# A change to a kernel

A Trainium2 kernel in Tile. Each change is traced through the code before it is run; then its result is given, and at the end why.

## The inputs

From the reference program:

~~~python
D_MODEL = 1024
BATCH = 1
SEQ = 1024
DEPTH = 1
D_RNN = 1024
N_LRU_BLOCKS = 16
LRU_BLOCK = D_RNN // N_LRU_BLOCKS
CONV_WIDTH = 4
LRU_C = 8.0
ATTN_GROUPS = ((128, 1), (512, 4), (2048, 16))
N_GROUPS = len(ATTN_GROUPS)
HEADS_PER_GROUP = 4
HEAD_DIM = 128
ATTN_WIDTH = N_GROUPS * HEADS_PER_GROUP * HEAD_DIM
ATTN_OUT_WIDTH = HEADS_PER_GROUP * HEAD_DIM
ROPE_DIM = HEAD_DIM // 4
ROPE_THETA = 500000.0
Q_BLOCK = 128
N_BRANCHES = 2
D_FF = ((8 * D_MODEL // 3 + 255) // 256) * 256
IN_WIDTH = 2 * D_RNN + 3 * ATTN_WIDTH + N_BRANCHES * D_MODEL
EPS = 1e-6
NEG = -1e30
kernel_name = "hawk_dilated_attn_hybrid_block"
_drawn_inputs = setup_inputs
def setup_inputs(seed: int = 0) -> dict:
    key = jax.random.key(seed)
    ks = jax.random.split(key, 24)
    f32 = jnp.float32
    def nrm(k, shape, fan_in):
        return jax.random.normal(k, shape, f32) * (fan_in ** -0.5)
    def gain(k):
        return 1.0 + 0.02 * jax.random.normal(k, (DEPTH, D_MODEL), f32)
    x = jax.random.normal(ks[0], (BATCH, SEQ, D_MODEL), f32)
    offset = jax.random.randint(ks[1], (BATCH, 1), 0, 4096, dtype=jnp.int32)
    positions = offset + jnp.arange(SEQ, dtype=jnp.int32)[None, :]
    u = jax.random.uniform(ks[2], (DEPTH, D_RNN), f32, 0.9, 0.999)
    a_base = u ** (1.0 / LRU_C)
    lru_lambda = jnp.log(a_base) - jnp.log1p(-a_base)
    return {
        "x": x,
        "positions": positions,
        "pre_mix_norm": gain(ks[3]),
        "w_in": nrm(ks[4], (DEPTH, D_MODEL, IN_WIDTH), D_MODEL),
        "conv_w": nrm(ks[5], (DEPTH, CONV_WIDTH, D_RNN), CONV_WIDTH),
        "conv_b": 0.01 * jax.random.normal(ks[6], (DEPTH, D_RNN), f32),
        "w_rg": nrm(ks[7], (DEPTH, N_LRU_BLOCKS, LRU_BLOCK, LRU_BLOCK), LRU_BLOCK),
        "b_rg": 0.01 * jax.random.normal(ks[8], (DEPTH, D_RNN), f32),
        "w_ig": nrm(ks[9], (DEPTH, N_LRU_BLOCKS, LRU_BLOCK, LRU_BLOCK), LRU_BLOCK),
        "b_ig": 0.01 * jax.random.normal(ks[10], (DEPTH, D_RNN), f32),
        "lru_lambda": lru_lambda,
        "w_lru_proj": nrm(ks[11], (DEPTH, D_RNN, D_MODEL), D_RNN),
        "w_attn_proj": nrm(ks[12], (DEPTH, ATTN_OUT_WIDTH, D_MODEL), ATTN_OUT_WIDTH),
        "w_out": nrm(ks[13], (DEPTH, D_MODEL, D_MODEL), D_MODEL),
        "post_mix_norm": gain(ks[14]),
        "pre_ffn_norm": gain(ks[15]),
        "w_ffn_gate": nrm(ks[16], (DEPTH, D_MODEL, D_FF), D_MODEL),
        "w_ffn_up": nrm(ks[17], (DEPTH, D_MODEL, D_FF), D_MODEL),
        "w_ffn_down": nrm(ks[18], (DEPTH, D_FF, D_MODEL), D_FF),
        "post_ffn_norm": gain(ks[19]),
    }
def setup_inputs(seed=0):
    import zlib
    import numpy as np
    out = dict(_drawn_inputs(seed))
    spreads = {}
    factors = {'b_rg': 8.0,
     'b_ig': 8.0,
     'post_mix_norm': 3.489,
     'pre_ffn_norm': 3.426,
     'post_ffn_norm': 4.918}
    for name, (base, spread) in spreads.items():
        noise = np.random.default_rng([zlib.crc32(name.encode()), seed]).standard_normal(out[name].shape)
        drawn = base * np.exp(spread * noise) if base else spread * noise
        out[name] = __import__('jax').numpy.asarray(drawn.astype(out[name].dtype))
    for name, factor in factors.items():
        out[name] = (out[name] * factor).astype(out[name].dtype)
    return out
~~~

## The kernel

This version passes the check below. Parts that the changes do not touch are left out, as marked.

~~~python
import math
from contextlib import ExitStack, contextmanager
import concourse.bass as bass
import concourse.tile as tile
from concourse import mybir
from concourse._compat import with_exitstack
F32 = mybir.dt.float32
F32R = mybir.dt.float32r
I32 = mybir.dt.int32
AF = mybir.ActivationFunctionType
OP = mybir.AluOpType
PSUM = bass.MemoryType.PSUM
DRAM = bass.MemoryType.DRAM
S = 1024
D = 1024
KT = D // 128
NT = S // 128
NH = 4
NG = 3
DFF = 2816
NF = DFF // 128
EPS = 1e-6
NEG = -1e30
LRU_C = 8.0
QSCALE = 128 ** -0.5
WARM = 16
PRE = 4
PRE1 = 2
W4 = 2
P1B = 2
HB = (0, 1, 10, 19)
STEPS = tuple((s.split()[0], int(s.split()[1])) for s in "s0 0,e0 2,s1 2,e1 3,st 3,s2 3,e2 5,w2 6,mg 5,w1 6,v0 7,m0 8,a0 8,a1 8,w0 10,a2 11,a3 12,a4 14,a5 14".split(","))
STEPS0 = tuple((s.split()[0], int(s.split()[1])) for s in "s0 -3,e0 -3,s1 -2,e1 -2,st 0,s2 -1,e2 -1,mg 1,w2 1,w1 1,m0 4,w0 5,v0 -1,a0 4,a1 4,a2 5,a3 8,a4 8,a5 8".split(","))
EP0 = 178
EARLYA = ((188, (-3,)),)
EARLYW = ((185, 0), (189, 1))
UT = 2
EARLYP = {6: (0,), 7: (1,)}
ORDER = [(s[0], int(s[1])) for s in "t6 h1 p2 p3 x5 h0 t7 x6 x4 h2 x7 h3".split()]
# ... lines 40 to 43 left out
V_CB, V_BR, V_BI, V_LAM, V_CW, V_GP, V_END = 0, 8, 16, 24, 32, 64, 72
C_ID, C_M, C_M2, C_INV, C_SGN, C_END = 0, 128, 384, 512, 513, 514
def two_pi_parts():
    import numpy as np
    c1 = np.floor(2 * np.pi * 2 ** 9) / 2 ** 9
    c2 = np.floor((2 * np.pi - c1) * 2 ** 22) / 2 ** 22
    c3 = 2 * np.pi - c1 - c2
    return float(c1), float(c2), float(c3)
@with_exitstack
def block(ctx, tc, a, out):
    nc = tc.nc
    V, A, G, T = nc.vector, nc.scalar, nc.gpsimd, nc.tensor
    const = ctx.enter_context(tc.tile_pool(name="const", bufs=1))
    sm = ctx.enter_context(tc.tile_pool(name="sm", bufs=2))
    wctx = ExitStack()
    wp = wctx.enter_context(tc.tile_pool(name="wp", bufs=3, reuse_waits="tile"))
    vctx = ExitStack()
    vp = vctx.enter_context(tc.tile_pool(name="vp", bufs=2, reuse_waits="tile"))
    xctx = ExitStack()
    xf = xctx.enter_context(tc.tile_pool(name="xf", bufs=1, reuse_waits="tile"))
    rctx = ExitStack()
    w0p = rctx.enter_context(tc.tile_pool(name="w0p", bufs=2, reuse_waits="tile"))
    sctx = ExitStack()
    sp = sctx.enter_context(tc.tile_pool(name="sp", bufs=1, reuse_waits="tile"))
    bp = None
    hctx = ExitStack()
    hp = hctx.enter_context(tc.tile_pool(name="hp", bufs=4, side="right", reuse_waits="tile"))
    pp = ctx.enter_context(tc.tile_pool(name="pp", bufs=8, space=PSUM))
    dp = ctx.enter_context(tc.tile_pool(name="dp", bufs=1, space=DRAM))
    def b4(name, dt=F32, shape=(128, 1024)):
        return bp.tile(list(shape), dt, name=name, tag="b4")
    def ps(name="ps"):
        return pp.tile([128, 512], F32, name=name, tag="ps")
    def f(t):
        return t.bitcast(F32)
    def split(src, hi, lo, he=None, le=None):
        if he is G:
            G.tensor_scalar(hi, src, 1.0, 0.0, op0=OP.mult, op1=OP.add)
        else:
            A.activation(hi, src, AF.Copy)
        (le or V).tensor_sub(lo, src, f(hi))
    last_ld = [None]
    def load(dst, src):
        if last_ld[0] is None:
            last_ld[0] = nc.sync.dma_start(dst, src)
        else:
            with tc.issue_after(last_ld[0].ins):
                last_ld[0] = nc.sync.dma_start(dst, src)
    def wraw(name="wraw", shape=(128, 1024)):
        return wp.tile(list(shape), F32, name=name, tag="wraw", bufs=2)
    def load_split(src, hi, lo, he=None, le=None, raw=None):
        raw = raw or wraw()
        load(raw, src)
        split(raw, hi, lo, he, le)
    def wunit(src, n=1024, he=None, le=None, raw=None):
        hi = wp.tile([128, n], F32R, name="whi", tag="whi")
        lo = wp.tile([128, n], F32R, name="wlo", tag="wlo")
        load_split(src, hi, lo, he, le, raw and raw("wr"))
        return hi, lo
    def h_tiles(name):
        ts = [hp.tile([128, 4, 1024], F32R, name=f"{name}{u}", tag="h16") for u in range(2)]
        return ts, [ts[k // 4][:, k % 4, :] for k in range(KT)]
    def mm3(o, terms, first=True, last=True):
        n = len(terms)
        for i, (lh, ll, rh, rl) in enumerate(terms):
            T.matmul(o, lh, rh, start=(first and i == 0), stop=False)
            T.matmul(o, lh, rl, start=False, stop=False)
            T.matmul(o, ll, rh, start=False, stop=(last and i == n - 1))
    def gain_bc(ap, name, eng=None, mk=None):
        t = (mk or b4)(name)
        (eng.dma_start if eng else load)(t, bass.AP(tensor=ap.tensor, offset=ap.offset, ap=[[0, 128], [1, D]]))
        return t
    warm = sm.tile([128, 1], F32, name="warm", bufs=1)
    V.memset(warm, 1.0)
    A.activation(warm, warm, AF.Sqrt)
    epsc = sp.tile([128, 1], F32, name="epsc")
    V.memset(epsc, EPS)
    gneg, gpos = (sp.tile([128, 8], F32, name=n) for n in ("gneg", "gpos"))
    wz = sp.tile([128, 640], F32R, name="wz")
    V.memset(f(wz), 0.0)
    ones = sp.tile([128, 128], F32, name="ones")
    V.memset(ones, 1.0)
    pw = ps("pw")
    def keep_warm(n):
        for i in range(n):
            T.matmul(pw, wz[:, 0:128], wz[:, 128:640], start=True, stop=True)
    keep_warm(WARM)
    A.dma_start(gpos, a["vecs"][:, V_GP:V_END])
    cst = const.tile([128, C_END], F32, name="cst")
    A.dma_start(cst, a["consts"])
    vec = const.tile([128, V_GP], F32, name="vec")
# ... lines 135 to 138 left out
    def vcol(base, i):
        return vec[:, base + i:base + i + 1]
    last_act = [None]
    last_dve = [None]
    last_rb = [None]
    def rstd_of(ss):
        v = sm.tile([128, 1], F32, name="rv", bufs=4)
        V.tensor_scalar(v, ss, 1.0 / D, EPS, op0=OP.mult, op1=OP.add)
        s = sm.tile([128, 1], F32, name="rs", bufs=4)
        last_act[0] = A.activation(s, v, AF.Sqrt)
        r = sm.tile([128, 1], F32, name="rr", bufs=4)
        V.reciprocal(r, s)
        q = sm.tile([128, 1], F32, name="rq", bufs=4)
        V.scalar_tensor_tensor(q, r, v, r, op0=OP.mult, op1=OP.mult)
        V.tensor_scalar(q, q, -0.5, 1.5, op0=OP.mult, op1=OP.add)
        o = sm.tile([128, 1], F32, name="ro", bufs=4)
        last_dve[0] = V.tensor_mul(o, r, q)
        return o
    def norm_rows(src, gain, xn=None):
        if xn is None:
            xn = b4("xn")
        ss = sm.tile([128, 1], F32, name="ss", bufs=4)
        A.activation(xn, src, AF.Square, accum_out=ss)
        V.scalar_tensor_tensor(xn, src, rstd_of(ss), gain, op0=OP.mult, op1=OP.mult)
        return xn
    def nat(t, g):
        if g == 0:
            return t
        if g == 1:
            return t.rearrange("p (n i r) -> p n r i", n=2, r=4)
        return t.rearrange("p (m j) -> p j m", j=8)
    def srt(t, g):
        if g == 0:
            return t
        if g == 1:
            return t.rearrange("p (n r i) -> p n r i", n=2, r=4)
        return t.rearrange("p (j m) -> p j m", j=8)
    def half_in(p, g):
        if g == 0:
            return p
        if g == 1:
            return p.rearrange("p (i r) -> p r i", r=4)
        return p.rearrange("p (m j) -> p j m", j=8)
    def half_out(t, g, u):
        if g < 2:
            v = t[:, 512 * u:512 * u + 512]
            return v if g == 0 else v.rearrange("p (r i) -> p r i", r=4)
        return t.rearrange("p (j m) -> p j m", j=8)[:, :, 64 * u:64 * u + 64]
    def w_terms(w, k_, xh, xl, u, base=0):
        wh, wl = w
        c = slice(512 * u, 512 * u + 512)
        return [(wh[:, base + 128 * k:base + 128 * k + 128], wl[:, base + 128 * k:base + 128 * k + 128],
                 xh[k][:, c], xl[k][:, c]) for k in range(k_)]
    class Quad:
        pool = up = X = None
        P1B, W4 = 2, 1
        NAMES = dict(P1="b11", P2="b21", P6="t2", P7="t3", P5="t1", P3="b22", P4="t4")
        w = None
        def __init__(self, src, out, start=None, done=None):
            self.src, self.out, self.start, self.done = src, out, start, done
        def unit(self, src, names):
            hi = wp.tile([128, 1024], F32R, name="whi", tag="whi")
            lo = wp.tile([128, 1024], F32R, name="wlo", tag="wlo")
            split(src, hi, lo)
            for s, n in enumerate(names):
                c = slice(512 * s, 512 * s + 512)
                self.w[n] = hi[:, c], lo[:, c]
        def raw(self, s, name=None):
            if name:
                raw = Quad.pool.tile([128, 1024], F32, name=name)
            else:
                raw = wp.tile([128, 1024], F32, name="wraw", tag="wraw", bufs=2)
            load(raw, self.src[s])
            return raw
        def pre(self, name=None):
            self.w = {}
            self.unit(self.raw(0, name), ("P1", "P2"))
        def prep(self):
            r0, r1 = self.raw(0), self.raw(1)
            lo_, hi_ = slice(0, 512), slice(512, 1024)
            sa = Quad.pool.tile([128, 1024], F32, name="sa")
            sb = Quad.pool.tile([128, 1024], F32, name="sb")
            G.tensor_add(sb[:, lo_], r1[:, lo_], r1[:, hi_])
            G.tensor_sub(sa[:, lo_], sb[:, lo_], r0[:, lo_])
            G.tensor_sub(sa[:, hi_], r0[:, lo_], r1[:, lo_])
            G.tensor_sub(sb[:, hi_], r0[:, hi_], sa[:, lo_])
            if self.w is None:
                self.w = {}
                self.unit(r0, ("P1", "P2"))
            self.unit(sa, ("P6", "P7"))
            self.unit(sb, ("P5", "P3"))
            h4 = Quad.pool.tile([128, 512], F32R, name="w4h", bufs=Quad.W4)
            l4 = Quad.pool.tile([128, 512], F32R, name="w4l")
            split(r1[:, hi_], h4, l4)
            self.w["P4"] = h4, l4
        def mm(self, p):
            bank = ps("pq")
            wh, wl = self.w[p]
            xh, xl = Quad.X[self.NAMES[p]]
            mm3(bank, [(wh[:, 128 * k:128 * k + 128], wl[:, 128 * k:128 * k + 128],
                        xh[:, k, :], xl[:, k, :]) for k in range(4)])
            return bank
        def start_mm(self):
            self.b = self.mm("P1"), self.mm("P2")
        def keep(self):
            self.p1 = Quad.pool.tile([128, 512], F32, name="p1", bufs=Quad.P1B)
            A.activation(self.p1, self.b[0], AF.Copy)
        def head(self):
            self.start_mm()
            self.keep()
        def first(self):
            if self.start:
                self.start()
            self.out(0, 0, self.b[1], self.p1)
        def body(self):
            def plus(bank, x):
                y = Quad.up.tile([128, 512], F32, name="uw", bufs=3)
                V.tensor_add(y, bank, x)
                return y
            u2 = plus(self.mm("P6"), self.p1)
            yield
            w = plus(self.mm("P5"), u2)
            yield
            self.out(0, 1, self.mm("P3"), w)
            yield
            bank = self.mm("P7")
            self.out(1, 1, bank, w)
            v = plus(bank, u2)
            yield
            self.out(1, 0, self.mm("P4"), v)
# ... lines 269 to 271 left out
    def run_quads(quads, pre, tick=None):
        quads[0].prep()
        for j in range(pre):
            quads[j].first()
        for j, q in enumerate(quads):
            if j + 1 < len(quads):
                quads[j + 1].prep()
            for _ in q.body():
                if tick:
                    tick()
            if pre <= j + 1 < len(quads):
                quads[j + 1].head()
                if tick:
                    tick()
                quads[j + 1].first()
                if tick:
                    tick()
    rtd = dp.tile([NG, 2, 16, S], F32, name="rtd")
    lv = const.tile([128, 6, 8], F32, name="lv")
# ... lines 291 to 297 left out
        V.tensor_scalar(s2, e, 2.0, None, op0=OP.add)
# ... lines 299 to 304 left out
        V.scalar_tensor_tensor(ac, ac, 1.0, s_, op0=OP.add, op1=OP.mult)
        V.scalar_tensor_tensor(c8, ac, 2.0, y, op0=OP.mult, op1=OP.add)
        V.tensor_scalar(c8, c8, LRU_C, None, op0=OP.mult)
        V.tensor_scalar(nc8, c8, -1.0, None, op0=OP.mult)
    VT = {}
    vd = dp.tile([2, NG, S, 256], F32, name="vd")
    def v_block(pr, g, u):
        if g == 0:
            return vd[pr, g, 512 * u:512 * u + 512].rearrange("(p t) n -> p t n", t=4)
        if g == 1:
            return vd[pr, g, 512 * u:512 * u + 512].rearrange("(i r) n -> i r n", r=4)
        return vd[pr, g].rearrange("(i r) n -> i r n", r=8)[:, 4 * u:4 * u + 4]
    hth, hTh = h_tiles("hth")
    htl, hTl = h_tiles("htl")
    LO, HI = slice(0, 512), slice(512, 1024)
    def xq(name, shape=(128, 1024)):
        return xf.tile(list(shape), F32, name=name, tag="x", bufs=10)
    X = [xq("x", (128, 2, 512)) for _ in range(10)]
    xt = dict(zip(((1, 2), (1, 3), (2, 0), (2, 1), (0, 0), (0, 1), (1, 0), (1, 1), (0, 2), (0, 3)), X))
    x2 = [xt[2, j] for j in range(2)]
    def pair(ts, j, h):
        return ts[j // 2][:, 2 * (j % 2):2 * (j % 2) + 2, 512 * h:512 * h + 512]
    def x_load(h, j):
        load(xt[h, j], a["xT"][256 * j:256 * j + 256, 512 * h:512 * h + 512].rearrange("(k p) n -> p k n", p=128))
    W0, R0, XN = [], [], []
    def w0_load(j):
        R0.append(wraw() if j < 2 else w0p.tile([128, 1024], F32, name="w0r", tag="w0r"))
        load(R0[j], a["w_v0"][j])
    def w0_split(j):
        if j < 3:
            hi = wp.tile([128, 1024], F32R, name="whi", tag="whi")
            lo = wp.tile([128, 1024], F32R, name="wlo", tag="wlo")
        else:
            hi = sp.tile([128, 1024], F32R, name="w0h")
            lo = sp.tile([128, 1024], F32R, name="w0l")
        for k, c in enumerate((LO, HI)):
            gk = gpos[:, 2 * j + k:2 * j + k + 1]
            G.tensor_scalar(hi[:, c], R0[j][:, c], gk, 1.0, op0=OP.mult, op1=OP.mult)
            last_dve[0] = V.scalar_tensor_tensor(lo[:, c], R0[j][:, c], gk, f(hi[:, c]), op0=OP.mult, op1=OP.subtract)
        W0.append([t.rearrange("p (k n) -> p k n", n=512) for t in (hi, lo)])
    def put(h, j):
        hi = pair(hth, j, h)
        last_act[0] = A.activation(hi, xt[h, j], AF.Copy)
        last_dve[0] = V.tensor_sub(pair(htl, j, h), xt[h, j], f(hi))
    def row_load(t):
        XN.append(sp.tile([128, 1024], F32, name="xn", bufs=4))
        load(XN[t], a["x"][128 * t:128 * t + 128, :])
    def squares(t, ss):
        sq = sp.tile([128, 1024], F32, name="sq")
        last_act[0] = A.activation(sq, XN[t], AF.Square, accum_out=ss[:, t % 4:t % 4 + 1])
    def rates(ss):
        s = sp.tile([128, 4], F32, name="rs4", bufs=2)
        last_act[0] = A.activation(s, ss, AF.Sqrt, bias=epsc, scale=1.0 / D)
        r = sp.tile([128, 4], F32, name="rr4", bufs=2)
        V.reciprocal(r, s)
        e = sp.tile([128, 4], F32, name="re4", bufs=2)
# ... lines 361 to 364 left out
        dg = sp.tile([128, 4, 128], F32, name="dg")
        for t in range(4):
            last_dve[0] = V.tensor_scalar(dg[:, t], ident, e[:, t:t + 1], None, op0=OP.mult)
        rb = ps("prb")
        last_rb[0] = T.matmul(rb, ones, dg.rearrange("p t n -> p (t n)"), start=True, stop=True)
        return r, rb
    def normed(h, j, rb):
        for k in range(2):
            x = xt[h, j][:, k]
            V.scalar_tensor_tensor(x, x, gneg[:, 2 * j + k:2 * j + k + 1], rb, op0=OP.mult, op1=OP.mult)
    def v0_mm(bk, h, j):
        def mm(k, t, i):
            c = slice(512 * h + 128 * t, 512 * h + 128 * t + 128)
            x, w = ((hTh, 0), (hTh, 1), (hTl, 0))[i]
            T.matmul(bk[t], x[k][:, c], W0[j][w][:, k % 2], start=(k == 0 and i == 0), stop=(k == KT - 1 and i == 2))
        if j == 0 and h == 0:
            for i in range(3):
                for k in range(2):
                    for t in range(4):
                        mm(k, t, i)
        else:
            for k in range(2 * j, 2 * j + 2):
                for t in range(4):
                    for i in range(3):
                        mm(k, t, i)
    def v0_out(bk, h, r):
        vs = sp.tile([128, 4, 512], F32, name="vs0")
        for t in range(4):
            A.activation(vs[:, t, :], bk[t], AF.Copy, scale=r[:, t:t + 1])
        for pr in range(2):
            G.dma_start(v_block(pr, 0, h), vs[:, :, 256 * pr:256 * pr + 256])
    def x_diffs(j):
        b11, b12, b21, b22 = (xt[h, 2 * u + j] for u in range(2) for h in range(2))
        V.tensor_sub(b11, b12, b11)
        V.tensor_sub(x2[j], b22, b11)
        V.tensor_sub(b21, b21, x2[j])
        V.tensor_sub(b12, b22, b12)
# ... lines 402 to 414 left out
    ss = [sp.tile([128, 4], F32, name=f"ss{h}") for h in range(2)]
    for j in range(4):
        if j == 0:
            w0_split(j)
            with tc.issue_after(last_dve[0].ins):
                put(0, j)
        else:
            with tc.issue_after(last_dve[0].ins):
                put(0, j)
                w0_split(j)
        if j < 3:
            v0_mm(bk0, 0, j)
    for t in range(4):
        squares(t, ss[0])
    r0, rb = rates(ss[0])
    with tc.issue_after(last_rb[0].ins):
        v0_mm(bk0, 0, 3)
    for j in range(2):
# ... lines 433 to 441 left out
    v0_mm(bk1, 1, 0)
    r1, rb = rates(ss[1])
    with tc.issue_after(last_act[0].ins):
        v0_out(bk0, 0, r0)
    with tc.issue_after(last_rb[0].ins):
        v0_mm(bk1, 1, 1)
    v0_mm(bk1, 1, 2)
    v0_mm(bk1, 1, 3)
    with tc.issue_after(last_dve[0].ins):
        for j in range(4):
            normed(1, j, rb)
        for j in range(4):
            put(0, j)
    v0_out(bk1, 1, r1)
    sctx.close()
    tctx = ExitStack()
    tp = tctx.enter_context(tc.tile_pool(name="tp1", bufs=1, side="right", reuse_waits="tile"))
    X1 = {n: [tp.tile([128, 4, 512], F32R, name=f"{n}{s}1") for s in "hl"] for n in ("t1", "t3", "t4")}
    X1["b11"] = hth[0][:, :, LO], htl[0][:, :, LO]
    X1["t2"] = hth[0][:, :, HI], htl[0][:, :, HI]
    X1["b21"] = hth[1][:, :, LO], htl[1][:, :, LO]
    X1["b22"] = hth[1][:, :, HI], htl[1][:, :, HI]
    def x_split(n, src):
        for j in range(2):
            c = slice(2 * j, 2 * j + 2)
            A.activation(X1[n][0][:, c], src[j], AF.Copy)
            V.tensor_sub(X1[n][1][:, c], src[j], f(X1[n][0][:, c]))
    def x_sums(t, fl, x2c, X, names):
        c0 = slice(128 * t - 512, 128 * t - 384)
        c1 = slice(128 * t, 128 * t + 128)
        b11, b12 = fl[0][:, :, c0], fl[0][:, :, c1]
        b21, b22 = fl[1][:, :, c0], fl[1][:, :, c1]
        def put(n, src):
            if n in names:
                hi, lo = X[n][0][:, :, c0], X[n][1][:, :, c0]
                A.activation(hi, src, AF.Copy)
                V.tensor_sub(lo, src, f(hi))
        def diff(o, p, q):
            G.tensor_sub(o, p, q)
            return o
        put("t1", diff(b11, b12, b11))
        put("t2", diff(x2c, b22, b11))
        put("t4", diff(b21, b21, x2c))
        put("t3", diff(b12, b22, b12))
        put("b22", b22)
    def rope_tables():
        whole = [xq("rot") for _ in range(3)]
        pos_i, ang, nn, nh, tmp = (whole[i // 2][:, 384 * (i % 2):384 * (i % 2) + 384] for i in range(5))
        pos_i = pos_i.bitcast(I32)
        pos = a["positions"]
        A.dma_start(pos_i.rearrange("p (g n) -> p g n", g=NG),
                    bass.AP(tensor=pos.tensor, offset=pos.offset, ap=[[384, 8], [0, 16], [1, 384]]))
        V.tensor_copy(ang, pos_i)
        c1, c2, c3 = two_pi_parts()
        MAGIC = 1.5 * 2 ** 23
        V.tensor_scalar(ang, ang, cst[:, C_INV:C_INV + 1], None, op0=OP.mult)
        V.tensor_scalar(nn, ang, 1.0 / (2 * math.pi), MAGIC, op0=OP.mult, op1=OP.add)
        V.tensor_scalar(nn, nn, -MAGIC, None, op0=OP.add)
        V.tensor_scalar(nh, nn, 2.0 ** -11, MAGIC, op0=OP.mult, op1=OP.add)
        V.tensor_scalar(nh, nh, -MAGIC, 2.0 ** 11, op0=OP.add, op1=OP.mult)
        V.tensor_sub(tmp, nn, nh)
        for cc, parts in ((c1, (nh, tmp)), (c2, (nh, tmp)), (c3, (nn,))):
            for part in parts:
                V.scalar_tensor_tensor(ang, part, -cc, ang, op0=OP.mult, op1=OP.add)
        V.tensor_scalar(ang, ang, -math.pi, math.pi, op0=OP.max, op1=OP.min)
        V.scalar_tensor_tensor(tmp, ang, -1.0, ang, op0=OP.mult, op1=OP.min)
        V.tensor_scalar(tmp, tmp, math.pi / 2, None, op0=OP.add)
        A.activation(nn, ang, AF.Sin)
        A.activation(nh, tmp, AF.Sin)
        for s, src in ((0, nh), (1, nn)):
            for g in range(NG):
                G.dma_start(rtd[g, s].rearrange("f (b n) -> b f n", b=8), src[:, 128 * g:128 * g + 128])
    def v_mm(w, n):
        wh, wl = (t.rearrange("p (k n) -> p k n", n=256) for t in w)
        xh, xl = X1[n]
        bk = [ps("pv") for _ in range(2)]
        for q in range(4):
            mm3(bk[q // 2][:, 256 * (q % 2):256 * (q % 2) + 256],
                [(xh[:, k, 128 * q:128 * q + 128], xl[:, k, 128 * q:128 * q + 128], wh[:, k, :], wl[:, k, :])
                     for k in range(4)])
        return bk
    def v_split(src):
        hi = wp.tile([128, 1024], F32R, name="whi", tag="whi")
        lo = wp.tile([128, 1024], F32R, name="wlo", tag="wlo")
        A.activation(hi, src, AF.Copy)
        last_dve[0] = V.tensor_sub(lo, src, f(hi))
        return hi, lo
    def v_start(g):
        return [v_mm(wunit(a["w_v"][0, g - 1, u]), n) for u, n in enumerate(("b11", "b21"))]
    def v_raw(g):
        r = [None] * 5
        for n in (2, 3, 0, 4, 1):
            if g == 1:
                r[n] = xq("vr")
            elif n in (2, 3):
                r[n] = w0p.tile([128, 1024], F32, name="vr", tag="w0r")
            elif n == 1:
                r[n] = xq("vr")
            else:
                r[n] = wraw()
            if n < 4:
                load(r[n], a["w_v"][n // 2, g - 1, n % 2])
        return r
    def v_sums(r):
        a11, a12, a21, a22, s3 = r
        V.tensor_sub(s3, a11, a21)
        V.tensor_add(a21, a21, a22)
        V.tensor_sub(a11, a21, a11)
        last_dve[0] = V.tensor_sub(a12, a12, a11)
    def v_quad(g, b, nxt, r, late=()):
        def add2(name, bk, x, y=None):
            if y is None:
                y = xq(name)
            for n, c in enumerate((LO, HI)):
                V.tensor_add(y[:, c], bk[n], x[:, c])
            return y
        def out(pr, u, bk, x):
            t = vp.tile([128, 4, 256], F32, name="vs")
            add2(None, bk, x, t.rearrange("p q n -> p (q n)"))
            G.dma_start(vd[pr, g, 512 * u:512 * u + 512].rearrange("(q p) n -> p q n", p=128), t)
        a11, a12, a21, a22, s3 = r
        p1 = xq("vp1")
        for n, c in enumerate((LO, HI)):
            A.activation(p1[:, c], b[0][n], AF.Copy)
        out(0, 0, b[1], p1)
        late = list(late)
        def split_and(src):
            w = v_split(src)
            if late:
                late.pop(0)()
            return w
        u2 = add2("vu", v_mm(split_and(a11), "t2"), p1)
        w = add2("vw", v_mm(split_and(a21), "t1"), u2)
        out(0, 1, v_mm(split_and(a12), "b22"), w)
        bk = v_mm(v_split(s3), "t3")
        out(1, 1, bk, w)
        v = add2("vw", bk, u2)
        b2 = v_mm(v_split(a22), "t4")
        if nxt:
            nb = v_start(nxt)
        out(1, 0, b2, v)
        return nb if nxt else None
    b = v_start(2)
    r = v_raw(2)
    v_sums(r)
    x_diffs(0)
    x_diffs(1)
    x_split("t2", x2)
    put(1, 2)
    put(1, 3)
    def x_late(n, x):
        def go():
            with tc.issue_after(last_dve[0].ins):
                x_split(n, x)
        return go
    b = v_quad(2, b, 1, r, (x_late("t1", [xt[0, 0], xt[0, 1]]), x_late("t3", [xt[1, 0], xt[1, 1]]),
                            x_late("t4", [xt[0, 2], xt[0, 3]])))
    r = v_raw(1)
    v_sums(r)
    v_quad(1, b, None, r)
    rope_tables()
    kinds = {n: dp.tile([8, 128, S], F32, name=n + "d") for n in ("xr", "gr", "gl", "ga")}
    qkd = dp.tile([NG, NH, 2, 128, S], F32, name="qkd")
    ld = dp.tile([8, 128, S], F32, name="ld")
    def proj(w0, w1, fn, dst, g=0):
        def start():
            q.fb = [op1.tile([128, 1024], F32, name="fb", bufs=3) for _ in range(2)]
        def out(n, u, bank, add):
            t = q.fb[n]
            o = half_out(t, g, u)
            V.tensor_add(o, half_in(bank, g), half_in(add, g))
            if fn is not None:
                A.activation(o, o, fn)
        def done():
            for n in range(2):
                G.dma_start(dst[n], q.fb[n])
        q = Quad((w0, w1), out, start, done)
        return q
    def wpair(name, fn, i):
        k = {"xr": "w_xr", "gr": "w_gr", "gl": "w_g", "ga": "w_g"}[name]
        b = 2 * i + (8 if name == "ga" else 0)
        return proj(a[k][b], a[k][b + 1], fn, kinds[name][2 * i:2 * i + 2])
    q1 = []
    for i in range(4):
        q1 += [wpair("gr", AF.Gelu_apprx_tanh, i), wpair("xr", None, i)]
    for g in range(NG):
        for h in range(NH):
            q1.append(proj(a["w_q"][4 * g + h], a["w_k"][4 * g + h], None, qkd[g, h], g))
    for n in ("gl", "ga"):
        q1 += [wpair(n, AF.Sigmoid, i) for i in range(4)]
    Quad.X = X1
    def b2(name, dt=F32, shape=(128, 512)):
        return lp.tile(list(shape), dt, name=name, tag="b2")
    LW = {}
# ... lines 636 to 656 left out
    def lru_b(cb, u):
# ... lines 658 to 666 left out
        A.activation(at_, r, AF.Exp, scale=nc8[:, cb:cb + 1])
        A.activation(r, r, AF.Tanh, scale=c8[:, cb:cb + 1])
        A.activation(a2, at_, AF.Square)
        V.scalar_tensor_tensor(a2, a2, 1.0, r, op0=OP.add, op1=OP.mult)
# ... lines 671 to 677 left out
        V.tensor_tensor_scan(i, at_, i, 0.0, op0=OP.mult, op1=OP.add)
        if u == 0:
            c = LW[cb, "c"] = sm.tile([128, 1], F32, name="carry", bufs=4)
# ... lines 681 to 683 left out
    RT = {}
    def rotate_load(g, u):
        c = slice(512 * u, 512 * u + 512)
        t = RT[g, u] = [b2(n) for n in ("rq1", "rq2", "rcs", "rsn")]
        for i in range(2):
            load(t[i], qkd[g, :, :, 16 * i:16 * i + 16, c].rearrange("h s p n -> (h s) p n"))
        for i in range(2):
            load(t[2 + i], rtd[g, i, :, c].unsqueeze(0).broadcast_to([8, 16, 512]))
    def rotate(g, u):
        t1, t2, cs, sn = RT.pop((g, u))
        m1, m2 = b2("rm1"), b2("rm2")
        V.tensor_mul(m1, t2, sn)
        V.tensor_mul(m2, t1, sn)
        V.tensor_mul(t1, t1, cs)
        V.tensor_mul(t2, t2, cs)
        V.tensor_sub(t1, t1, m1)
        V.tensor_add(t2, t2, m2)
        c = slice(512 * u, 512 * u + 512)
        for i, t in enumerate((t1, t2)):
            G.dma_start(qkd[g, :, :, 16 * i:16 * i + 16, c].rearrange("h s p n -> (h s) p n"), t)
    def late_rates():
        with tc.issue_after(last_dve[0].ins):
            decay_rates()
# ... lines 707 to 715 left out
    clock = [0]
    def tick():
        clock[0] += 1
        for fn, args in todo.pop(clock[0], ()):
            fn(*args)
# ... lines 721 to 728 left out
    ap = actx.enter_context(tc.tile_pool(name="ap", bufs=2, reuse_waits="tile"))
    lp = lctx.enter_context(tc.tile_pool(name="lp", bufs=B2, reuse_waits="tile"))
    op1 = fctx.enter_context(tc.tile_pool(name="op1", bufs=1, side="right", reuse_waits="tile"))
    Quad.pool = Quad.up = fctx.enter_context(tc.tile_pool(name="qp", bufs=1, side="right", reuse_waits="tile"))
    QK = {}
    ep = None
    def fetch_qk(h, g):
        if (h, g) not in QK and h < NH:
            QK[h, g] = [ebuf("qk") for _ in range(2)]
            for s in range(2):
                load(QK[h, g][s], qkd[g, h, s])
    def ebuf(name):
        return ep.tile([128, 1024], F32, name=name, tag="e")
    PB = {}
    ST = {}
    def has_prev(g, tt):
        return (g == 0 and tt > 0) or (g == 1 and tt >= 4)
    def scores(h, g, i):
        fetch_qk(h, g)
        q, k = QK[h, g]
        if h not in ST:
            ST[h] = {"J": ap.tile([128, 2, 3, 8], F32, name="J")}
        if i == 0:
            ST[h]["mx", g] = ap.tile([128, 8], F32, name="mx", bufs=3)
            ST[h]["pb", g] = {}
        mx = ST[h]["mx", g]
        W = 128 if g == 2 else 256
# ... lines 756 to 782 left out
    def expo(h, g):
        J = ST[h]["J"]
        if g == 2:
            nm, dn = J[:, 0, 2, :], J[:, 1, 2, :]
        else:
            st = ap.tile([128, 2, 8], F32, name=f"st{g}")
# ... lines 789 to 801 left out
    def stats0(h):
        J = ST[h]["J"]
        p = ps("ptr")
        T.transpose(p[0:16, 0:128], ST[h][0].rearrange("p s t -> p (s t)"), ident)
        rw = ap.tile([16, 128], F32, name="rw", bufs=1)
        A.activation(rw, p[0:16, 0:128], AF.Copy)
        for s in range(2):
            A.dma_start(J[:, s, 0, :], rw[8 * s:8 * s + 8, :])
    def merge(h):
        J = ST[h]["J"]
        nM = ap.tile([128, 8], F32, name="nM")
        V.tensor_tensor(nM, J[:, 0, 0, :], J[:, 0, 1, :], op=OP.min)
        V.tensor_tensor(nM, nM, J[:, 0, 2, :], op=OP.min)
        e = ap.tile([128, 3, 8], F32, name="je")
        V.tensor_sub(e, nM[:, None, :].to_broadcast([128, 3, 8]), J[:, 0])
        A.activation(e, e, AF.Exp)
        w = ap.tile([128, 3, 8], F32, name="jw")
        V.tensor_mul(w, e, J[:, 1])
        z = ap.tile([128, 8], F32, name="jz")
# ... lines 821 to 824 left out
        rw = ap.tile([8, 128], F32, name="rwc", bufs=1)
        G.dma_start(rw, e[:, 0, :])
        c1 = ap.tile([128, 8], F32, name="cw1")
# ... lines 828 to 831 left out
    def merge0(h):
        p = ps("ptr")
        T.transpose(p[:, 0:8], ST[h]["c"][0], ident[0:8, 0:8])
        c0 = ap.tile([128, 8], F32, name="cw0")
        A.activation(c0, p[:, 0:8], AF.Copy)
        ST[h]["c"][0] = c0
    OT = {}
    def weigh(h, g):
        for tt in range(8):
            pbt = PB[h, g, tt]
            if g < 2 and not has_prev(g, tt):
                pbt = pbt[:, 128:]
            G.tensor_scalar(pbt, pbt, ST[h]["c"][g][:, tt:tt + 1], 1.0, op0=OP.mult, op1=OP.mult)
    def values(pr, g, u):
        if (pr, g, u) not in VT:
            VT[pr, g, u] = rbuf("vt", "r0" if g == 2 or (g == 1 and u) else "r2").rearrange("p (t n) -> p t n", n=256)
            load(VT[pr, g, u], v_block(pr, g, u))
        return VT[pr, g, u]
    def attend(h):
# ... lines 851 to 863 left out
        late = None
        for job in jobs + [None]:
            if job is not None:
# ... lines 867 to 871 left out
                pts = ptp.tile([128, 512], F32, name="pts")
# ... lines 873 to 896 left out
    def at(c, fn, *args):
        plan.setdefault(c, []).append((fn, args))
    def run(gen, n):
        for _ in range(n):
            next(gen, None)
    def after(c):
        for fn, args in plan.pop(c, ()):
            fn(*args)
    for h in range(NH):
        g = attend(h)
        steps = dict(
            s0=[(scores, h, 0, i) for i in range(4)] + [(fetch_qk, h, 1)], e0=[(expo, h, 0)],
            s1=[(scores, h, 1, i) for i in range(4)] + [(fetch_qk, h, 2)], e1=[(expo, h, 1)],
            st=[(stats0, h)], s2=[(scores, h, 2, i) for i in range(2)] + [(fetch_qk, h + 1, 0)],
            e2=[(expo, h, 2)], mg=[(merge, h)], w2=[(weigh, h, 2)], w1=[(weigh, h, 1)],
            m0=[(merge0, h)], w0=[(weigh, h, 0)], v0=[(values, h // 2, u, v) for u in (2, 1, 0) for v in range(2)])
        for n in range(6):
            steps[f"a{n}"] = [(run, g, 2 if n < 5 else 4)]
        for n, t in STEPS if h else STEPS0:
            for fn, *args in steps[n]:
                at(t + HB[h], fn, *args)
    for j in range(PRE1):
        q1[j].keep()
    def open_ep():
        nonlocal ep
        lctx.close()
        ep = ectx.enter_context(tc.tile_pool(name="ep", bufs=6, reuse_waits="tile"))
    todo.setdefault(EP0, []).append((open_ep, ()))
    YL = {}
    def yl_weights(nb):
        YL[nb] = wunit(a["w_lp"][nb])
# ... lines 928 to 931 left out
    run_quads(q1, PRE1, tick)
# ... lines 933 to 937 left out
    bp = bctx.enter_context(tc.tile_pool(name="bp", bufs=B4, reuse_waits="tile"))
    ptp = bctx.enter_context(tc.tile_pool(name="ptp", bufs=3, reuse_waits="tile"))
    hctx = ExitStack()
    rp = hctx.enter_context(tc.tile_pool(name="rp", bufs=1, side="right", reuse_waits="tile"))
    def rbuf(name, tag, dt=F32):
        return rp.tile([128, 1024], dt, name=name, tag=tag, bufs=4)
    lraw = [rbuf("lraw", "r0") for _ in range(4)]
    lTh = [rbuf("lTh", "r1", F32R) for _ in range(4)]
    lraw += [rbuf("lraw", "r2") for _ in range(4)]
    lTl = [rbuf("lTl", "r3", F32R) for _ in range(4)]
    lTh += [b4("lTh", F32R) for _ in range(4)]
    lTl += [b4("lTl", F32R) for _ in range(4)]
    m1d = dp.tile([KT, 128, S], F32, name="m1d")
    mixd = dp.tile([KT, 128, S], F32, name="mixd")
    x1d = dp.tile([S, D], F32, name="x1d")
    def yl_fetch(nb):
        if nb < KT:
            if nb not in YL:
                YL[nb] = wunit(a["w_lp"][nb])
            YL[nb] = YL[nb], b4("mix")
            load(YL[nb][1], kinds["gl"][nb])
    def yl_chain(nb, u, half):
        w, mx = YL[nb]
        c = slice(512 * u, 512 * u + 512)
        if half == 0:
            YL["p"] = ps("py")
        py = YL["p"]
        mm3(py, w_terms(w, KT, lTh, lTl, u)[4 * half:4 * half + 4], half == 0, half == 1)
        if half:
            V.tensor_mul(mx[:, c], py, mx[:, c])
            if u:
                G.dma_start(m1d[nb], mx)
# ... lines 970 to 999 left out
            py = ps("py")
# ... lines 1001 to 1008 left out
    xp_ = right.enter_context(tc.tile_pool(name="xp_", bufs=1, side="right", reuse_waits="tile"))
    XB = {n: [xp_.tile([128, 4, 512], F32R, name=f"{n}{s}") for s in "hl"] for n in ("b11", "b21")}
    h2ctx = ExitStack()
    h2p = h2ctx.enter_context(tc.tile_pool(name="h2p", bufs=1, side="right", reuse_waits="tile"))
    h2f = [h2p.tile([128, 4, 1024], F32, name=f"h2f{u}") for u in range(2)]
    wo = []
    G0 = 2
    def post_norm(bk, gain, resid, dst=None):
        y = b4("y")
        s2 = sm.tile([128, 2], F32, name="ss2", bufs=4)
        for n in range(2):
            A.activation(y[:, 512 * n:512 * n + 512], bk[n], AF.Square, accum_out=s2[:, n:n + 1])
        ss = sm.tile([128, 1], F32, name="ss", bufs=4)
# ... lines 1022 to 1032 left out
    XN = {}
    def e_post(t, bk):
        xt = ebuf("xt2")
        load(xt, a["x"][128 * t:128 * t + 128, :])
        y = post_norm(bk, gpm, xt)
        G.dma_start(x1d[128 * t:128 * t + 128, :], y)
        xn = None
        if t >= NT - 2:
            xn = wp.tile([128, 1024], F32, name="xnw", tag=("whi", "wlo")[t % 2])
        XN[t] = norm_rows(y, gpre, xn)
# ... lines 1043 to 1056 left out
    def mix_split(src, shape):
        hi = wp.tile(shape, F32R, name="mhi", tag="whi")
        lo = wp.tile(shape, F32R, name="mlo", tag="wlo")
        load_split(src, hi, lo, raw=wraw("mraw", shape))
        return hi, lo
    FO = {}
    def hidden(i):
        def start():
            FO[i] = op.tile([128, 4, 512], F32, name="fo", bufs=2)
        def gate(n, u, bank, add):
            g = FO[i][:, 2 * n + u, :]
            V.tensor_add(g, bank, add)
            A.activation(g, g, AF.Silu)
        def up(n, u, bank, add):
            g = FO[i][:, 2 * n + u, :]
            ut = op.tile([128, 512], F32, name="ut", bufs=UT)
            V.tensor_add(ut, bank, add)
            G.tensor_mul(g, g, ut)
        def sums():
            g = FO[i]
            s = op.tile([128, 3, 512], F32, name="fs", bufs=1)
            G.tensor_add(s[:, 0], g[:, 1], g[:, 3])
            G.tensor_sub(g[:, 1], g[:, 0], g[:, 1])
            G.tensor_sub(s[:, 1], s[:, 0], g[:, 0])
            G.tensor_sub(s[:, 2], g[:, 2], s[:, 1])
            G.dma_start(fd[i, :, 0:4], g)
            G.dma_start(fd[i, :, 4:7], s)
# ... lines 1084 to 1086 left out
    quads = [q for i in range(NF // 2) for q in hidden(i)]
    def pre(j):
        quads[j].pre((None, None, None, None)[j])
    banks = {t: [ps("pe"), ps("pe")] for t in range(G0)}
# ... lines 1091 to 1103 left out
    def mix_tile(t):
        return mix_split(mixd[:, :, 128 * t:128 * t + 128].rearrange("k p n -> p k n"), [128, KT, 128])
    nxt = [mix_tile(G0), mix_tile(G0 + 1)]
# ... lines 1107 to 1126 left out
    tp = left.enter_context(tc.tile_pool(name="tp", bufs=1, reuse_waits="tile"))
    fp = left.enter_context(tc.tile_pool(name="fp", bufs=1, reuse_waits="tile"))
    for n in ("t2", "t3", "t1", "b22", "t4"):
        XB[n] = [tp.tile([128, 4, 512], F32R, name=f"{n}{s}") for s in "hl"]
    Quad.pool, Quad.X, Quad.P1B, Quad.W4 = fp, XB, PRE, 2
    fd = dp.tile([NF // 2, 128, 7, 512], F32, name="fd")
    def x_cols(t):
        x2 = fp.tile([128, 512], F32, name="x2", bufs=2).rearrange("p (k n) -> p k n", k=4)
        x_sums(t, h2f, x2, XB, XB)
# ... lines 1136 to 1139 left out
    op = octx.enter_context(tc.tile_pool(name="op", bufs=1, side="right", reuse_waits="tile"))
    Quad.up = op
    run_quads(quads, PRE)
    LAST = 2
    LOOK = 2
    EARLY = 1
    NP = NF // 2
    GROUPS = [(0,)] + [(i, i + 1) for i in range(1, NP, 2)]
    def down(bk, t, i, w):
        ts = slice(128 * t, 128 * t + 128)
        ah, al, bh, bl = w
        o = bk[t]
        T.matmul(o, ah[:, ts], bh, start=(i == 0), stop=False)
        T.matmul(o, ah[:, ts], bl, start=False, stop=False)
        T.matmul(o, al[:, ts], bh, start=False, stop=(i == NP - 1))
    def four():
        return [ps("pd") for _ in range(4)]
    banks = four()
    for i in range(EARLY):
        raw = wp.tile([128, 1024], F32, name="wraw", tag="wraw", bufs=2)
        load(raw[:, LO], fd[i, :, 0])
        load(raw[:, HI], a["w_dn"][256 * i:256 * i + 128, LO])
        hi = wp.tile([128, 1024], F32R, name="whi", tag="whi")
        lo = wp.tile([128, 1024], F32R, name="wlo", tag="wlo")
# ... lines 1164 to 1170 left out
    yp = ctx.enter_context(tc.tile_pool(name="yp", bufs=1, reuse_waits="tile"))
    gl = ctx.enter_context(tc.tile_pool(name="gl", bufs=1, reuse_waits="tile"))
    ys = [[yp.tile([128, 1024], F32, name=f"y{u}{t}") for t in range(4)] for u in range(2)]
    gpf = yp.tile([128, 1024], F32, name="gpf")
    ya, yb = ys
    W = {}
    def w_down(g, odd, c):
        n = len(GROUPS[g])
        if (g, odd) not in W:
            W[g, odd] = gl.tile([128, n, 1024], F32, name="wd", tag=("we", "wo")[odd], bufs=len(GROUPS))
        r = 256 * GROUPS[g][0]
        load(W[g, odd][:, :, c], a["w_dn"][r:r + 256 * n, c].rearrange("(g o p) c -> o p g c", o=2, p=128)[odd])
    def fop(src, name, n):
        hi = gl.tile([128, n, 512], F32R, name=name + "h", tag=name + "h", bufs=LOOK + 1)
        lo = gl.tile([128, n, 512], F32R, name=name + "l", tag=name + "l", bufs=LOOK + 1)
        split(src, hi, lo)
        return hi, lo
    def operands(p, g):
        i, n = GROUPS[g][0], len(GROUPS[g])
        ar = gl.tile([128, n, 512], F32, name="ar", tag="ar", bufs=2)
# ... lines 1191 to 1209 left out
    def square(y, n):
        c = slice(512 * n, 512 * n + 512)
        q = gl.tile([128, 512], F32, name="sq", tag="sq", bufs=2)
        A.activation(q, y[:, c], AF.Square, accum_out=SS[id(y)][:, n:n + 1])
    def gained(u, t, n):
        c, co = (slice(512 * k, 512 * k + 512) for k in (n, n ^ u))
        G.tensor_mul(ys[u][t][:, c], ys[u][t][:, c], gpf[:, co])
    def scale(u, t):
        s2 = SS[id(ys[u][t])]
        ss = sm.tile([128, 1], F32, name="ss", bufs=4)
        V.tensor_add(ss, s2[:, 0:1], s2[:, 1:2])
        RS[u, t] = rstd_of(ss)
    def finish(u, t):
        y = ys[u][t]
        tk = slice(512 * u + 128 * t, 512 * u + 128 * t + 128)
        xt = x1r.pop(0)
        r = RS[u, t]
        for n in range(2):
            c = slice(512 * n, 512 * n + 512)
            co = slice(512 * (n ^ u), 512 * (n ^ u) + 512)
            V.scalar_tensor_tensor(y[:, c], y[:, c], r, xt[:, co], op0=OP.mult, op1=OP.add)
            (nc.sync, A)[n].dma_start(out[tk, co], y[:, c])
    x1r = []
    def load_x1(q):
        x = gl.tile([128, 2, 1024], F32, name="x1r", tag="we", bufs=len(GROUPS))
        load(x, x1d[256 * q:256 * q + 256, :].rearrange("(g p) c -> p g c", p=128))
        x1r.extend(x[:, k] for k in range(2))
    SS, RS = {}, {}
    for y in ya + yb:
        SS[id(y)] = yp.tile([128, 2], F32, name="ssg", bufs=8)
# ... lines 1240 to 1264 left out
    BLOCK = {"P1": 0, "P2": 2, "P3": 6, "P6": 5, "P7": 1, "P5": 4, "P4": 3}
    steps = [(p, g) for p in BLOCK for g in range(EARLY if p == "P1" else 0, len(GROUPS))]
    ops = {}
    def fetch(n):
        if n < len(steps):
            ops[steps[n]] = operands(*steps[n])
# ... lines 1271 to 1300 left out
def _lay_out(i):
# ... lines 1302 to 1304 left out
    def nblocks(w):
        k, n = w.shape
        return np.ascontiguousarray(
            w.reshape(k // 128, 128, n // 128, 128).transpose(2, 1, 0, 3).reshape(n // 128, 128, k))
    def cols(v):
        return v.reshape(8, 128).T
    def token_orders(p):
        g1 = p.reshape(2, 128, 4).transpose(0, 2, 1)
        g2 = p.reshape(128, 8).T
        return np.ascontiguousarray(np.stack([v.reshape(8, 128) for v in (p, g1, g2)], axis=1))
# ... lines 1315 to 1352 left out
    c[:, C_INV] = np.tile(inv, 8)
    c[:, C_SGN] = np.tile(np.repeat(np.array([-1.0, 1.0], f32), 16), 4)
    o["consts"] = c
    return o
def INV_FREQ(np):
    return np.array([1, 0.440366596, 0.193922743, 0.0853971019, 0.0376060307, 0.0165604409, 0.00729266461, 0.00321144611, 0.00141421356, 0.000622772437, 0.000274248188, 0.000120769735, 5.31829573e-05, 2.34199997e-05, 1.03133852e-05, 4.54167048e-06], np.float32)
def kernel(**inputs):
# ... lines 1360 to 1366 left out
    for name, v in _lay_out(inputs).items():
        arrays[f"in_{name}"] = v
        args[name] = nc.dram_tensor(f"in_{name}", v.shape, _mybir.dt.from_np(v.dtype), kind="ExternalInput").ap()
    out = nc.dram_tensor("out", (S, D), _mybir.dt.float32, kind="ExternalOutput").ap()
# ... lines 1371 to 1375 left out
~~~

## The check

Each version is built for the chip and then run in the instruction-level simulator with its race detector on. The run must end, and the outputs must be finite and agree with the reference within bounds. A version can fail by a data race, a semaphore race, a deadlock, NaN or inf, wrong values, a read of memory that it has not written, or a refusal by the build. The simulator fills memory that was never written with NaN and refuses most reads of bytes that still belong to an earlier tile. Tile gives a tile its slot at its first write; tiles of one tag take their slots in the order in which the code first writes them, while other ready work may be reordered; a deadlock over slots is found when the kernel is built.

## Change 1, to the kernel above

~~~diff
--- before.py
+++ after.py
@@ -213,15 +213,16 @@
         def pre(self, name=None):
             self.w = {}
             self.unit(self.raw(0, name), ("P1", "P2"))
-        def prep(self):
+        def prep(self, first=None):
             r0, r1 = self.raw(0), self.raw(1)
             lo_, hi_ = slice(0, 512), slice(512, 1024)
             sa = Quad.pool.tile([128, 1024], F32, name="sa")
             sb = Quad.pool.tile([128, 1024], F32, name="sb")
-            G.tensor_add(sb[:, lo_], r1[:, lo_], r1[:, hi_])
-            G.tensor_sub(sa[:, lo_], sb[:, lo_], r0[:, lo_])
-            G.tensor_sub(sa[:, hi_], r0[:, lo_], r1[:, lo_])
-            G.tensor_sub(sb[:, hi_], r0[:, hi_], sa[:, lo_])
+            E = first or G
+            E.tensor_add(sb[:, lo_], r1[:, lo_], r1[:, hi_])
+            E.tensor_sub(sa[:, lo_], sb[:, lo_], r0[:, lo_])
+            E.tensor_sub(sa[:, hi_], r0[:, lo_], r1[:, lo_])
+            E.tensor_sub(sb[:, hi_], r0[:, hi_], sa[:, lo_])
             if self.w is None:
                 self.w = {}
                 self.unit(r0, ("P1", "P2"))
@@ -269,8 +270,8 @@
             if self.done:
                 self.done()
             yield
-    def run_quads(quads, pre, tick=None):
-        quads[0].prep()
+    def run_quads(quads, pre, tick=None, first=None):
+        quads[0].prep(first)
         for j in range(pre):
             quads[j].first()
         for j, q in enumerate(quads):
@@ -320,7 +321,7 @@
     def xq(name, shape=(128, 1024)):
         return xf.tile(list(shape), F32, name=name, tag="x", bufs=10)
     X = [xq("x", (128, 2, 512)) for _ in range(10)]
-    xt = dict(zip(((1, 2), (1, 3), (2, 0), (2, 1), (0, 0), (0, 1), (1, 0), (1, 1), (0, 2), (0, 3)), X))
+    xt = dict(zip(((0, 0), (0, 1), (1, 2), (1, 3), (2, 0), (2, 1), (1, 0), (1, 1), (0, 2), (0, 3)), X))
     x2 = [xt[2, j] for j in range(2)]
     def pair(ts, j, h):
         return ts[j // 2][:, 2 * (j % 2):2 * (j % 2) + 2, 512 * h:512 * h + 512]
@@ -393,12 +394,11 @@
             A.activation(vs[:, t, :], bk[t], AF.Copy, scale=r[:, t:t + 1])
         for pr in range(2):
             G.dma_start(v_block(pr, 0, h), vs[:, :, 256 * pr:256 * pr + 256])
-    def x_diffs(j):
-        b11, b12, b21, b22 = (xt[h, 2 * u + j] for u in range(2) for h in range(2))
-        V.tensor_sub(b11, b12, b11)
-        V.tensor_sub(x2[j], b22, b11)
-        V.tensor_sub(b21, b21, x2[j])
-        V.tensor_sub(b12, b22, b12)
+    def x_diff(n):
+        for j in range(2):
+            b11, b12, b21, b22 = (xt[h, 2 * u + j] for u in range(2) for h in range(2))
+            o, p, q = dict(t1=(b11, b12, b11), t2=(x2[j], b22, b11), t4=(b21, b21, x2[j]), t3=(b12, b22, b12))[n]
+            last_dve[0] = V.tensor_sub(o, p, q)
     for j in range(4):
         x_load(0, j)
         w0_load(j)
@@ -465,7 +465,7 @@
         for j in range(2):
             c = slice(2 * j, 2 * j + 2)
             A.activation(X1[n][0][:, c], src[j], AF.Copy)
-            V.tensor_sub(X1[n][1][:, c], src[j], f(X1[n][0][:, c]))
+            last_dve[0] = V.tensor_sub(X1[n][1][:, c], src[j], f(X1[n][0][:, c]))
     def x_sums(t, fl, x2c, X, names):
         c0 = slice(128 * t - 512, 128 * t - 384)
         c1 = slice(128 * t, 128 * t + 128)
@@ -510,7 +510,7 @@
         A.activation(nh, tmp, AF.Sin)
         for s, src in ((0, nh), (1, nn)):
             for g in range(NG):
-                G.dma_start(rtd[g, s].rearrange("f (b n) -> b f n", b=8), src[:, 128 * g:128 * g + 128])
+                (A if s else nc.sync).dma_start(rtd[g, s].rearrange("f (b n) -> b f n", b=8), src[:, 128 * g:128 * g + 128])
     def v_mm(w, n):
         wh, wl = (t.rearrange("p (k n) -> p k n", n=256) for t in w)
         xh, xl = X1[n]
@@ -530,7 +530,7 @@
         return [v_mm(wunit(a["w_v"][0, g - 1, u]), n) for u, n in enumerate(("b11", "b21"))]
     def v_raw(g):
         r = [None] * 5
-        for n in (2, 3, 0, 4, 1):
+        for n in (2, 0, 3, 4, 1):
             if g == 1:
                 r[n] = xq("vr")
             elif n in (2, 3):
@@ -546,9 +546,10 @@
         a11, a12, a21, a22, s3 = r
         V.tensor_sub(s3, a11, a21)
         V.tensor_add(a21, a21, a22)
-        V.tensor_sub(a11, a21, a11)
-        last_dve[0] = V.tensor_sub(a12, a12, a11)
-    def v_quad(g, b, nxt, r, late=()):
+        last_dve[0] = V.tensor_sub(a11, a21, a11)
+    def v_sum4(r):
+        V.tensor_sub(r[1], r[1], r[0])
+    def v_quad(g, b, nxt, r, late=(), w1=None):
         def add2(name, bk, x, y=None):
             if y is None:
                 y = xq(name)
@@ -570,7 +571,7 @@
             if late:
                 late.pop(0)()
             return w
-        u2 = add2("vu", v_mm(split_and(a11), "t2"), p1)
+        u2 = add2("vu", v_mm(w1 or split_and(a11), "t2"), p1)
         w = add2("vw", v_mm(split_and(a21), "t1"), u2)
         out(0, 1, v_mm(split_and(a12), "b22"), w)
         bk = v_mm(v_split(s3), "t3")
@@ -583,23 +584,33 @@
         return nb if nxt else None
     b = v_start(2)
     r = v_raw(2)
-    v_sums(r)
-    x_diffs(0)
-    x_diffs(1)
-    x_split("t2", x2)
-    put(1, 2)
-    put(1, 3)
-    def x_late(n, x):
-        def go():
-            with tc.issue_after(last_dve[0].ins):
-                x_split(n, x)
-        return go
-    b = v_quad(2, b, 1, r, (x_late("t1", [xt[0, 0], xt[0, 1]]), x_late("t3", [xt[1, 0], xt[1, 1]]),
-                            x_late("t4", [xt[0, 2], xt[0, 3]])))
+    x_diff("t1")
+    x_diff("t2")
+    with tc.issue_after(last_dve[0].ins):
+        v_sums(r)
+    with tc.issue_after(last_dve[0].ins):
+        x_split("t2", x2)
+    with tc.issue_after(last_dve[0].ins):
+        w1 = v_split(r[0])
+    with tc.issue_after(last_dve[0].ins):
+        x_split("t1", [xt[0, 0], xt[0, 1]])
+        put(1, 2)
+        x_diff("t3")
+        put(1, 3)
+    def late_t3():
+        with tc.issue_after(last_dve[0].ins):
+            v_sum4(r2)
+            x_split("t3", [xt[1, 0], xt[1, 1]])
+    def late_t4():
+        x_diff("t4")
+        x_split("t4", [xt[0, 2], xt[0, 3]])
+    r2 = r
+    b = v_quad(2, b, 1, r, (late_t3, late_t4), w1)
     r = v_raw(1)
     v_sums(r)
+    v_sum4(r)
+    rope_tables()
     v_quad(1, b, None, r)
-    rope_tables()
     kinds = {n: dp.tile([8, 128, S], F32, name=n + "d") for n in ("xr", "gr", "gl", "ga")}
     qkd = dp.tile([NG, NH, 2, 128, S], F32, name="qkd")
     ld = dp.tile([8, 128, S], F32, name="ld")
@@ -929,7 +940,7 @@
         todo.setdefault(c, []).append((yl_weights, (nb,)))
     for n, (fn, args) in enumerate(EARLYA):
         todo.setdefault(fn, []).append((after, args))
-    run_quads(q1, PRE1, tick)
+    run_quads(q1, PRE1, tick, V)
     assert not todo
     fctx.close()
     tctx.close()
~~~

### Trace

1. Hunks in order.
- `prep(first)`: the four `sa`/`sb` sums run on `first or G`; `run_quads` hands `first` to `quads[0]`.
- `xt` keys are re-zipped onto the ten tiles of tag "x" (`bufs=10`).
- `x_diffs(j)` becomes `x_diff(n)`, one difference for both j.
- `x_split` records `last_dve`.
- The `rtd` stores move from `G` to `A` and `nc.sync`.
- `v_raw` order becomes (2, 0, 3, 4, 1); tags "x", "w0r", "wraw".
- `v_sums` loses the `a12` line to `v_sum4`; `v_quad` takes a ready split `w1` (tags "whi", "wlo", `bufs=3`).
- The driver is reordered, and `rope_tables()` (3 tiles of tag "x") moves ahead of `v_quad(1, ...)`.
- `run_quads(q1, PRE1, tick, V)`.

2. `prep` on VectorE. All operands are fp32 SBUF tiles of 128 partitions starting at partition 0, so both inputs start in one quadrant. The order `sb[lo]`, `sa[lo]`, `sa[hi]`, `sb[hi]` and the arithmetic are kept. The second `run_quads(quads, PRE)` passes `None` and stays on `G`.

3. `rtd` stores. Source and destination are both F32, so no cast needs the GpSimd queue. Each DMA writes 128 runs of 128 elements. `rotate_load` reads `rtd`, a pool tile, so Tile orders the read after the write whichever queue issues it.

4. Order of the in-place differences. Old: t1 `b11=b12-b11`, t2 `x2=b22-b11`, t4 `b21=b21-x2`, t3 `b12=b22-b12`. New traced order: t1, t2, t3, then t4 inside `late_t4`.
- t2 needs the new `b11`: `x_diff("t1")` precedes it.
- t3 overwrites `b12`, whose old value only t1 reads, and t1 is earlier.
- t4 reads `x2` and overwrites `xt[0,2]`, `xt[0,3]`; their splits by `put(0, j)` were traced long before.
- `put(1, 2)` and `put(1, 3)` only read `b22`.

5. Is every `X1` operand written before its matmul? With `w1` given, `split_and(a11)` is skipped, so two `split_and` calls meet two late functions.
- `v_mm(w1, "t2")` follows `x_split("t2", x2)`.
- `split_and(a21)` splits, then fires `late_t3`; "t1" was split in the driver.
- `late_t3` runs `v_sum4(r2)`: `r[1]-r[0]`, with `r[0]` already `a21-a11`. It is traced before `split_and(a12)`.
- That call fires `late_t4` ahead of `v_mm(..., "t4")`; "b22" comes from the two `put`s.
- For g=1, `v_sum4(r)` follows `v_sums(r)` directly.
The arithmetic equals the old one.

6. "whi"/"wlo" slots. `v_start(2)` takes two, `w1` the third; the split of `a21` reuses the first, released by the P1 matmuls, which depend on nothing later. "wraw" (2 slots) still sees `r[0]`, then `r[4]`; "w0r" sees `r[2]`, then `r[3]`.

7. Tag "x", sequence of first writes after the ten `X` tiles (index from 10):
- 10 `r[1]` of g=2; 11 `vp1`; 12 `vu`; 13 `vw` (w); 14 `vw` (v).
- g=1 `v_raw`: 15 `a21`, 16 `a11`, 17 `a22`, then 18 `a12` and 19 `s3` (the load of `a12` is written in `v_raw`, `s3` first in `v_sums`; in `tile()` order these two swap, which changes nothing below).
- New: 20, 21, 22 the rope tiles; 23 `vp1`; 24 `vu`; 25 w; 26 v.
- Old: 20 `vp1`; 21 `vu`; 22 w; 23 v; 24 to 26 rope.

8. Does the g=2 phase fit? Tile 10 needs one `X` tile released. `xt[0,0]` and `xt[0,1]` are last read by `x_split("t1")`, which needs no new "x" tile; this is why `v_sum4` left `v_sums`, whose VectorE ops are pinned earlier. Tile 11 takes the second. `xt[1,2]` is free after `put(1,2)` and t3, `xt[1,3]` after `put(1,3)`: room for 12 and 13. `v_sum4` in `late_t3` needs tile 10, which has its slot by then. `x2` is held until t4, which is traced inside `v_quad` and needs no new slot. No cycle here.

9. Does the g=1 phase fit? Count live tiles if any free slot may be taken. Tiles 15 to 19 hold five slots, rope three, `vp1` one, `vu` one: ten. At w (25), `a11` has been split (`v_split(a11)` feeds `vu`), `a21` too, `vp1` is released after `vu` is formed, and the rope tiles release after `rope_tables`' own chain. At v (26) `a12` and `s3` are split as well; `vu`, w, `a22` remain. There is room.

10. The stricter case: slots handed on in rotation, tile n waiting on tile n-10.
- 20 waits on 10 (released at `split_and(a12)` of g=2), 21 on 11, 22 on 12 (`vu`, last read by v of g=2).
- 23 waits on 13, 24 on 14: both released by g=2's `out` calls.
- 25 (w) waits on 15 = `a21`, last read by `split_and(a21)`, which feeds w itself.
- 26 (v) waits on 16 = `a11`, released early.
With the old order (2, 3, 0, ...) tile 16 would be `a22`, split after v is traced; the swap to (2, 0, 3, ...) removes that dependence. For the g=1 loads: 15 to 19 wait on `X[5..9]` = `xt[2,1]`, `xt[1,0]`, `xt[1,1]`, `xt[0,2]`, `xt[0,3]`, all released by `late_t3`/`late_t4`. For 10 to 14: `xt[0,0]`, `xt[0,1]`, `xt[1,2]`, `xt[1,3]`, `xt[2,0]`, matching step 8. That rotation takes the key order as the order of first writes; the lines 402 to 414 that load the tiles are left out.

11. Queue neighbours. Can a load that waits for a slot block the sync queue? `load` chains `issue_after`. The `r[1]` load waits on `x_split("t1")`, which needs the loads of `r[2]`, `r[0]`, `r[3]` through the pinned `v_sums`; all three are chained earlier. The g=1 loads follow those of `v_start(1)` and wait only on g=2 work. `A.dma_start(pos_i...)` waits on tile 10's release, which does not depend on it. Tile 23 (`vp1`, on ScalarE) is first written after the rope tiles, whose first writes need only `pos_i`, `cst` and slots.

12. The `issue_after` edges each point from a later traced instruction to an earlier one on VectorE, the same direction as the data edges. PSUM use per `v_mm` is two banks of tag "ps", in an unchanged sequence; no pool grows.

13. Weighing. No operand is illegal, the values are the same, and every read has an earlier writer. The riskiest new access is the first write of the three rope tiles inside the g=1 phase of tag "x", where a slot cycle would be a build-time deadlock. The count of ten in step 9 and `for n in (2, 0, 3, 4, 1):` close it. The version is expected to pass, with a slot deadlock as the residual risk.

Verdict before the run: it passes the check (chance of passing: 82 in 100).

### Result

The version passed the check.

## Why change 1 passed

A near version deadlocked:

~~~text
DeadlockException: Deadlock detected!
Tile x_127 (needed by I-629, InstTensorTensor from kernel.py::401) is waiting for a slot of tag 'x' (without tag= or offset=, a tile's tag is its name) of pool 'xf' (bufs=10); all of that tag's slots are held by vr_624, x_124, x_125, x_126, x_128, x_129, x_130, x_131, x_132, x_133.
If the tiles on a line above must be live at the same time, raise bufs= for their tag or give some of them another tag.
  line 1382, in kernel: with _tile.TileContext(nc) as tc:
~~~

From that version to this one:

~~~diff
--- before.py
+++ after.py
@@ -322,5 +322,5 @@
         return xf.tile(list(shape), F32, name=name, tag="x", bufs=10)
     X = [xq("x", (128, 2, 512)) for _ in range(10)]
-    xt = dict(zip(((1, 2), (1, 3), (2, 0), (2, 1), (0, 0), (0, 1), (1, 0), (1, 1), (0, 2), (0, 3)), X))
+    xt = dict(zip(((0, 0), (0, 1), (1, 2), (1, 3), (2, 0), (2, 1), (1, 0), (1, 1), (0, 2), (0, 3)), X))
     x2 = [xt[2, j] for j in range(2)]
     def pair(ts, j, h):
@@ -595,15 +595,15 @@
     with tc.issue_after(last_dve[0].ins):
         x_split("t1", [xt[0, 0], xt[0, 1]])
-        v_sum4(r)
         put(1, 2)
+        x_diff("t3")
         put(1, 3)
     def late_t3():
         with tc.issue_after(last_dve[0].ins):
-            x_diff("t3")
+            v_sum4(r2)
             x_split("t3", [xt[1, 0], xt[1, 1]])
     def late_t4():
-        with tc.issue_after(last_dve[0].ins):
-            x_diff("t4")
-            x_split("t4", [xt[0, 2], xt[0, 3]])
+        x_diff("t4")
+        x_split("t4", [xt[0, 2], xt[0, 3]])
+    r2 = r
     b = v_quad(2, b, 1, r, (late_t3, late_t4), w1)
     r = v_raw(1)
~~~

The tight spot is tag "x" (`bufs=10`) at `x_diff("t2")`. The check's rule decides it: a tile gets its slot at its first write, in code order. Eight `xt` tiles are loaded, `r[1] = xq("vr")` in `v_raw(2)` is the ninth, `x2[0]` the tenth, and `x2[1]` an eleventh that needs a release.

The message shows this state. `vr_624` and nine `x` tiles hold the slots, and `x_127`, the fourth of the ten `X` tiles and so `xt[2, 1]` by that version's keys, written by the `tensor_sub` in `x_diff`, waits.

The driver's `issue_after` chain starts at that write, so the VectorE reads in `x_split("t2")`, `x_split("t1")` and `put(1, 2)` cannot free a tile first. In the near version `late_t3` and `late_t4` were also pinned, to the splits of `a21` and `a12`, which both depend on that chain. No tile could be released.

In this version `late_t4` has no `issue_after`. Its j=0 half, `b21 - x2[0]` and then the split of `xt[0, 2]` into `X1["t4"]`, needs only `x2[0]` and no new "x" slot. It can run early, release `xt[0, 2]`, and let `x2[1]` in. `x_diff("t3")` is still pinned and `vr` is still released late, so neither helps; the re-zipped keys change neither the order of first writes nor any reader. Removing that pin alone was not run.

In the kernel before the change, the unpinned `x_diffs(0)` and `put(1, 2)` could release `xt[1, 2]`.

On a chip. No chip run of this version is shown, and a pass in the simulator leaves that open.

The trace in hindsight. The pass was reached by a wrong cause; the unpinned `late_t4` was never credited.
- Step 7: "first writes after the ten `X` tiles" is false; eight precede `r[1]`, and both `x2` follow it.
- Step 8: "Tile 10 needs one `X` tile released" is false; `r[1]` finds a free slot and `x2[1]` waits. Its claim that `x_split("t1")` needs no new "x" tile is false too: the VectorE half of that split is pinned behind the write of `x2[1]`, so it could not have made the room.
- Step 10: the rotation was a guess resting on left-out load lines; the message contradicts it, since `vr_624` and `x_124` hold slots together.
- Step 11: "The `r[1]` load waits on `x_split("t1")`" is false; it needs no "x" release. The wait of `A.dma_start(pos_i...)` on tile 10 rests on the rotation of step 10 and is unsupported.
- Step 13 named the rope tiles as riskiest; the pass settles that they fit, and the tight write was that of `x2[1]`, which neither the count of step 9 nor the `v_raw` order touches.

To carry over. When `issue_after` pins are added around a full tag, list its tiles by first write rather than by `tile()` call. For the first tile beyond `bufs`, find a holder none of whose reads or writes is pinned behind that tile's write or depends on it.
